# A change to a kernel

A Trainium2 kernel in Tile. Each change is traced through the code before it is run; then its result is given, and at the end why.

## The inputs

From the reference program:

~~~python
D_MODEL = 1024
BATCH = 1
SEQ = 256
DEPTH = 2
GRID_W = 64
CTX_LEN = 256
HEAD_DIM = 64
FOURIER_GROUPS = 4
FOURIER_GROUP_CH = 64
FOURIER_W = FOURIER_GROUPS * FOURIER_GROUP_CH
G_HEADS = 8
G_KV = 2
G_GROUP = G_HEADS // G_KV
W_HEADS = 4
W_KV = 2
W_GROUP = W_HEADS // W_KV
WINDOW = 128
Q_BLOCK = 128
N_BRANCH = 3
SPLIT_SIZES = (FOURIER_W,
               G_HEADS * HEAD_DIM, G_KV * HEAD_DIM, G_KV * HEAD_DIM,
               W_HEADS * HEAD_DIM, W_KV * HEAD_DIM, W_KV * HEAD_DIM,
               N_BRANCH * D_MODEL)
IN_W = sum(SPLIT_SIZES)
ROPE_THETA = 10000.0
N_EXPERTS = 16
CAPACITY_FACTOR = 2
EXPERT_FF = D_MODEL
EPS = 1e-6
NEG_INF = -1e30
MEM_LEN = 256
RMS_EPS = 1e-6
ROPE_THETA_2 = 500000.0
ROPE_FRACTION = 4
MOBA_HEADS = 6
MOBA_DIM = 64
MOBA_BLOCK = 256
MOBA_TOPK = 3
MOBA_Q_BLOCK = 64
DIFF_HEADS = 4
DIFF_QK_DIM = 32
DIFF_V_DIM = 64
SB_HEADS = 6
SB_DIM = 64
XATTN_HEADS = 4
XATTN_DIM = 128
MOBA_W = MOBA_HEADS * MOBA_DIM
SB_W = SB_HEADS * SB_DIM
def setup_inputs(seed=0):
    out = dict(first_inputs(seed))
    for name, value in second_inputs(seed + 1).items():
        if name != "x":
            out[name + "_2"] = value
    return out
def setup_inputs(seed=0):
    import zlib
    import numpy as np
    out = dict(_drawn_inputs(seed))
    spreads = {}
    factors = {'b_ada': 3.779,
     'norm1_g': 4.07,
     'q_norm_g': 8.0,
     'k_norm_g': 8.0,
     'sink': 8.0,
     'norm2_g': 2.988,
     'attn_norm_g_2': 3.559,
     'diff_lambda_q1_2': 4.236,
     'diff_lambda_k1_2': 4.689,
     'diff_head_norm_g_2': 8.0,
     'xattn_norm_g_2': 8.0,
     'mem_norm_g_2': 8.0,
     'final_norm_g_2': 2.734}
    for name, (base, spread) in spreads.items():
        noise = np.random.default_rng([zlib.crc32(name.encode()), seed]).standard_normal(out[name].shape)
        drawn = base * np.exp(spread * noise) if base else spread * noise
        out[name] = __import__('jax').numpy.asarray(drawn.astype(out[name].dtype))
    for name, factor in factors.items():
        out[name] = (out[name] * factor).astype(out[name].dtype)
    return out
~~~

## The kernel

This version passes the check below. Parts that the changes do not touch are left out, as marked.

~~~python
import heapq
import math
from contextlib import ExitStack
import numpy as np
import concourse.bacc as bacc
import concourse.bass as bass
import concourse.tile as tile
from concourse import mybir
from concourse.bass_utils import run_bass_kernel_spmd
F32 = mybir.dt.float32
F32R = mybir.dt.float32r
BF16 = mybir.dt.bfloat16
# ... lines 13 to 16 left out
D = 1024
# ... lines 18 to 32 left out
BUFS = {"W": (2048, 4), "HH": (2048, 1), "HL": (2048, 1), "OH": (2048, 1), "OL": (2048, 1), "Z0": (2048, 1), "Z1": (2048, 1),
        "QA": (2048, 1), "QB": (1024, 1), "KX": (2048, 1), "KC": (2048, 1), "G0": (2048, 1), "G1": (2048, 1), "XC": (2048, 1),
        "DFT": (2048, 1), "S4": (1024, 3), "S2": (512, 5), "wh": (512, 3), "wl": (512, 3), "gb": (1024, 1),
# ... lines 36 to 40 left out
PSUM_TAGS = ("lin", "aux", "acc")
O_LF, O_GQ, O_GK, O_GV, O_WQ, O_WK, O_WV, O_GATE = 0, 256, 768, 896, 1024, 1280, 1408, 1536
def constants():
# ... lines 44 to 55 left out
    inv = (np.float32(10000.0) ** (-np.arange(0, 32, 2, dtype=np.float32) / np.float32(32))).astype(np.float32)
# ... lines 57 to 70 left out
    i16 = (np.float32(1.0) / (np.float32(500000.0) ** (np.arange(0, 16, 2, dtype=np.float32) / np.float32(16)))).astype(np.float32)
    i8 = (np.float32(1.0) / (np.float32(500000.0) ** (np.arange(0, 8, 2, dtype=np.float32) / np.float32(8)))).astype(np.float32)
# ... lines 73 to 81 left out
def extras(f):
    def cols(a):
        return a.reshape(-1, 128).T
    def rows(*a):
        return np.broadcast_to(np.concatenate([v.reshape(-1) for v in a]), (128, sum(v.size for v in a)))
# ... lines 87 to 93 left out
def reduction_pieces():
# ... lines 95 to 98 left out
    for _ in range(8):
        p = round(rest / lsb) * lsb
        M.append(float(p))
        rest, lsb = rest - p, lsb / 128
    rest, lsb = two_pi, Fraction(2) ** -9
    for _ in range(3):
        p = round(rest / lsb) * lsb
        Q.append(float(p))
        rest, lsb = rest - p, lsb / 4096
    return M, Q
class Buffer:
    def __init__(self, make, row=0, after=None):
        self.make, self.row, self.after = make, row, after
        self.tile = None
        self.seen, self.ops = [], []
    def get(self):
        if self.tile is None:
            self.tile = self.make()
        return self.tile
class View:
    def __init__(self, buf, ap):
        self.buf, self.ap = buf, ap
        self.shape, self.dtype = tuple(ap.shape), ap.dtype
# ... lines 122 to 125 left out
    def bitcast(self, dt):
        return View(self.buf, self.ap.bitcast(dt))
    def unsqueeze(self, i):
        return View(self.buf, self.ap.unsqueeze(i))
    def to_broadcast(self, shape):
        return View(self.buf, self.ap.to_broadcast(shape))
    def resolve(self):
        t = self.buf.get()
        if t.dtype != self.dtype:
            t = t.bitcast(self.dtype)
        return bass.AP(t.tensor, self.ap.offset, self.ap.ap)
class Plan:
    UNITS = ("tensor", "scalar", "vector", "gpsimd", "sync")
    class Unit:
        def __init__(self, plan, u, eng):
            self.plan, self.u, self.eng = plan, u, eng
# ... lines 142 to 154 stand in the diff
        row = v.buf.row
        if not row:
            return 0, 128, 1
        ap = v.ap
        key = (row, ap.offset, ap.ap)
        if key not in self.masks:
# ... lines 161 to 164 left out
            while dims and dims[-1][0] <= 8 * max(run, 1):
                st, n = dims.pop()
# ... lines 167 to 173 left out
            self.masks[key] = (p0, p0 + ap.ap[0][1], bits)
        return self.masks[key]
    @staticmethod
    def cost(u, name, outs, ins, kw):
        o = outs[0]
        n = math.prod(o.shape[1:])
# ... lines 180 to 207 stand in the diff
        i = len(self.ops)
        deps = set()
        for write, group in ((False, ins), (True, outs)):
            for v in group:
                if not isinstance(v, View):
                    continue
                p0, p1, bits = self.where(v)
                keep, found = [], False
                for e in v.buf.seen:
                    j, q0, q1, m, wr = e
                    hit = (write or wr) and q0 < p1 and p0 < q1 and m & bits
                    if hit and j != i:
                        deps.add(j)
                        found = True
                        if write and p0 <= q0 and q1 <= p1 and not m & ~bits:
                            continue
                    keep.append(e)
                keep.append((i, p0, p1, bits, write))
                v.buf.seen = keep
                if not found and v.buf.after is not None:
                    deps.update(v.buf.after.ops)
                v.buf.ops.append(i)
        deps.discard(i)
        if u == 1 and name == "activation":
            f = kw.get("func", args[2] if len(args) > 2 else None)
            g = self.GROUPS.get(f)
            if g:
                cur, ops, last = self.group
                if cur is None or g == cur or (g == "x" and cur in "tl") or (cur == "x" and g in "tl"):
                    self.group[0] = g if cur in (None, "x") else cur
                else:
# ... lines 239 to 291 stand in the diff
                if est[j] < end + lat:
# ... lines 293 to 300 stand in the diff
        back = [[] for _ in range(n)]
        for j in range(n):
            for i, lat in succ[j]:
# ... lines 304 to 326 stand in the diff
        return a.resolve() if isinstance(a, View) else a
class Net:
    def __init__(self, tc, A, out, ctx, dbg=None, stop=None):
        self.tc, self.nc, self.A, self.out = tc, Plan(tc.nc), A, out
        self.dbg, self.stop = dbg or {}, stop
        self.sp = ctx.enter_context(tc.tile_pool(name="g", bufs=1))
        self.pp = ctx.enter_context(tc.tile_pool(name="pp", bufs=1, space=bass.MemoryType.PSUM))
        self.bufs, self.turn = {}, {}
# ... lines 335 to 341 stand in the diff
            return self.slot(SHARED[tag][i % len(SHARED[tag])])
        n, count = BUFS[tag]
        i = self.turn.get(tag, 0)
        self.turn[tag] = i + 1
        psum = tag in PSUM_TAGS
        key = f"{tag}{i % count}"
        old = self.bufs.get(key)
        if old is None or tag in MIXED:
            pool, name = self.pp if psum else self.sp, f"{key}_{i}"
            old = self.bufs[key] = Buffer(lambda: pool.tile([128, n], F32, name=name, tag=key), 0 if psum else n, old)
        return View(old, bass.AP(self.A["consts"].tensor, 0, [[n, 128], [1, n]]))
    def t(self, shape, dt, tag):
        n = math.prod(shape[1:])
        v = self.slot(tag)[:shape[0], :n]
        if dt != F32:
            v = v.bitcast(dt)
        if len(shape) > 2:
            k = "abcde"[:len(shape) - 1]
            v = v.rearrange("p (%s) -> p %s" % (" ".join(k), " ".join(k)), **dict(zip(k, shape[1:])))
        return v
    def persist(self, shape, dt, name):
        t = self.sp.tile(shape, dt, name=name, tag=name)
        return View(Buffer(lambda: t, math.prod(shape[1:])), t)
# ... lines 365 to 372 left out
    def dump(self, key, src, idx):
        if key in self.dbg:
            self.nc.sync.dma_start(self.dbg[key][idx], src)
# ... lines 376 to 383 left out
        return v
    def step(self, n=None):
        for _ in range(self.bgrate if n is None else n):
            if self.bg:
# ... lines 388 to 408 stand in the diff
                if kc // 4 not in slots:
# ... lines 410 to 417 stand in the diff
        ws = self.split_stream(src, blocks, K, order)
        for n0 in blocks:
            ps = [self.lin_ps() for _ in range(2)]
            for kc in order:
                wh, wl = next(ws)
                for t in range(2):
                    s = slice(t * 128, t * 128 + 128)
                    self.mm3(ps[t], hi[:, kc, s], lo[:, kc, s], wh, wl, kc == order[0], kc == order[-1])
            for t in range(2):
                evac(t, n0 - c0, ps[t])
    def linear_T(self, hi, lo, src, c0, evac, K=8):
        nc = self.nc
        ps = [self.lin_ps() for _ in range(2)]
        ws = self.split_stream(src, [c0], K, list(range(K)))
        for kc in range(K):
            wh, wl = next(ws)
            for c in range(4):
                o = ps[c // 2][:, (c % 2) * 256:(c % 2) * 256 + 256]
                cs = slice(c * 128, c * 128 + 128)
                st = kc == 0 and c % 2 == 0
                nc.tensor.matmul(o, wh[:, cs], hi[:, kc, :], start=st, stop=False, skip_group_check=True)
                nc.tensor.matmul(o, wl[:, cs], hi[:, kc, :], start=False, stop=False, skip_group_check=True)
# ... lines 440 to 452 stand in the diff
        nc.gpsimd.tensor_scalar(out=r, in0=ssq, scalar1=1.0 / width, scalar2=EPS, op0=ALU.mult, op1=ALU.add)
        nc.gpsimd.tensor_tensor(out=r, in0=r, in1=self.mhalf[:, :n], op=ALU.pow)
        return r
    def rms(self, x, out):
        nc = self.nc
        for t in range(2):
            ssq = self.small(1, "ssq")
            if out[t] is x[t]:
# ... lines 461 to 469 left out
    def to_T(self, xn, a, b, hi=None, lo=None, full=None):
        nc = self.nc
        for c2 in range(0, 8, 2):
# ... lines 473 to 477 left out
            for c in range(2):
                ch = c2 + c
                sc = a[:, ch:ch + 1]
                bi = b[:, ch:ch + 1] if b is not None else None
                if hi is not None:
                    if bi is not None:
                        nc.scalar.activation(hi[:, ch, :], v[:, c], AF.Identity, bias=bi, scale=sc)
                    else:
                        nc.scalar.activation(hi[:, ch, :], v[:, c], AF.Copy, scale=sc)
# ... lines 487 to 489 left out
                if hi is None and c == 1:
                    nc.scalar.activation(f, v[:, c], AF.Identity, bias=bi, scale=sc)
                elif bi is not None:
                    nc.vector.tensor_scalar(out=f, in0=v[:, c], scalar1=sc, scalar2=bi, op0=ALU.mult, op1=ALU.add)
                else:
                    nc.vector.tensor_scalar(out=f, in0=v[:, c], scalar1=sc, scalar2=None, op0=ALU.mult)
                if hi is not None:
                    (nc.gpsimd if c else nc.vector).tensor_tensor(out=lo[:, ch, :], in0=f, in1=hi[:, ch, :].bitcast(F32), op=ALU.subtract)
    def split_T(self, src, hi, lo, c4):
        nc = self.nc
        for t in range(2):
# ... lines 501 to 505 left out
            nc.scalar.activation(hi[:, c4:c4 + 4, s], v, AF.Copy)
            nc.vector.tensor_tensor(out=lo[:, c4:c4 + 4, s], in0=v, in1=hi[:, c4:c4 + 4, s].bitcast(F32), op=ALU.subtract)
# ... lines 508 to 512 left out
    def sub_scaled(self, out, f, hi, scale):
        nc = self.nc
        if scale == 1.0:
            nc.vector.tensor_tensor(out=out, in0=f, in1=hi.bitcast(F32), op=ALU.subtract)
        else:
            nc.vector.scalar_tensor_tensor(out=out, in0=f, scalar=scale, in1=hi.bitcast(F32), op0=ALU.mult, op1=ALU.subtract)
    def split_evac(self, hi, lo, ps, scale=1.0):
        self.nc.scalar.activation(hi, ps, AF.Copy, scale=scale)
        self.sub_scaled(lo, ps, hi, scale)
    def sml(self, name, o=0, n=None):
        a, w = SMALL[name]
        return self.small_t[:, a + o:a + o + (w if n is None else n)]
    def setup(self):
        nc, A = self.nc, self.A
# ... lines 527 to 543 left out
        nc.vector.scalar_tensor_tensor(out=ct, in0=ct, scalar=1.0, in1=cc, op0=ALU.add, op1=ALU.mult)
# ... lines 545 to 553 left out
    def setup2(self):
        nc, A = self.nc, self.A
# ... lines 556 to 581 left out
        for i in range(2):
            nc.vector.tensor_tensor(out=lq[:, 2 * i], in0=lq[:, 2 * i], in1=lq[:, 2 * i + 1], op=ALU.mult)
            nc.vector.tensor_reduce(out=dots[:, i], in_=lq[:, 2 * i], axis=AX.X, op=ALU.add)
        nc.scalar.activation(dots, dots, AF.Exp)
        for l in range(2):
            li = self.lam_init(l)
            nc.vector.tensor_tensor(out=self.nlam[:, l:l + 1], in0=dots[:, 1, l:l + 1], in1=dots[:, 0, l:l + 1], op=ALU.subtract)
            nc.vector.tensor_scalar(out=self.nlam[:, l:l + 1], in0=self.nlam[:, l:l + 1], scalar1=-li, scalar2=None, op0=ALU.add)
# ... lines 590 to 598 left out
        def sub(out, src, k, piece):
            stt(out=out, in0=k, scalar=-piece, in1=src, op0=ALU.mult, op1=ALU.add)
        ts(out=k1, in0=ang, scalar1=1.0 / (2 * math.pi * 4096), scalar2=MAGIC, op0=ALU.mult, op1=ALU.add)
        ts(out=k1, in0=k1, scalar1=-MAGIC, scalar2=None, op0=ALU.add)
# ... lines 603 to 606 left out
        ts(out=k2, in0=a3, scalar1=1.0 / (2 * math.pi), scalar2=MAGIC, op0=ALU.mult, op1=ALU.add)
        ts(out=k2, in0=k2, scalar1=-MAGIC, scalar2=None, op0=ALU.add)
# ... lines 609 to 616 left out
        nc.vector.tensor_tensor(out=r, in0=r, in1=a3, op=ALU.add)
        PI = 3.1415925
        ts(out=k1, in0=r, scalar1=math.pi / 2, scalar2=None, op0=ALU.add)
        ts(out=k2, in0=k1, scalar1=math.pi, scalar2=None, op0=ALU.is_gt)
        sub(k1, k1, k2, 2 * math.pi)
# ... lines 622 to 631 left out
    @staticmethod
    def lam_init(l):
        return 0.8 - 0.6 * math.exp(-0.3 * l)
    def ada_units(self, l, rs):
# ... lines 636 to 638 left out
        for r in rs:
            box = {}
            def unit(r=r, k=0, box=box):
                if k == 0:
                    box["ps"] = self.acc_ps()
# ... lines 644 to 650 left out
            units += [lambda unit=unit, k=k: unit(k=k) for k in range(8)]
        return units
    def ada_finish(self, l, r, ps):
        nc = self.nc
        ev = self.t([128, 512], F32, "S2")
        nc.scalar.activation(ev, ps, AF.Copy)
        pt = self.aux_ps()
        v = pt.rearrange("p (i w) -> p i w", i=4)
        for i in range(4):
            nc.tensor.transpose(v[:, i], ev[:, i * 128:i * 128 + 128], self.ident)
        mod = self.modT[l]
        bcol = self.sml("b_ada", 48 * l, 48)
        for s in range(2):
# ... lines 664 to 666 left out
            nc.vector.tensor_tensor(out=o, in0=i0, in1=b, op=ALU.add)
        for s in range(2):
            if r == 0:
                nc.vector.scalar_tensor_tensor(out=self.A1[l][:, 0, s, :], in0=mod[:, 8:16, s], scalar=1.0,
                                               in1=self.sml("norm1_g", 8 * l, 8), op0=ALU.add, op1=ALU.mult)
                nc.vector.tensor_copy(self.B1[l][:, 0, s, :], mod[:, 0:8, s])
            if r == 2:
                nc.vector.scalar_tensor_tensor(out=self.A1[l][:, 1, s, :], in0=mod[:, 32:40, s], scalar=1.0,
                                               in1=self.sml("norm2_g", 8 * l, 8), op0=ALU.add, op1=ALU.mult)
                nc.vector.tensor_copy(self.B1[l][:, 1, s, :], mod[:, 24:32, s])
    def gate_bcast(self, l, s, first, tag="gb", scale=1.0):
        nc = self.nc
        g = self.t([128, D], F32, tag)
        for h in range(2):
# ... lines 681 to 685 left out
            nc.scalar.activation(g[:, h * 512:h * 512 + 512], ps, AF.Copy, scale=scale)
# ... lines 687 to 707 left out
    def rope_apply(self, out, z, ct, st, H):
# ... lines 709 to 717 left out
        nc.vector.tensor_tensor(out=out, in0=out, in1=t2, op=ALU.add)
    def head_rstd(self, z, H, d=64):
# ... lines 720 to 723 left out
        nc.vector.tensor_reduce(out=ss, in_=sq.rearrange("p (h d) -> p h d", h=H), axis=AX.X, op=ALU.add)
        return self.rstd(ss, H, d)
    def stack_q(self, qf, H, dst, t, scale=1.0):
        nc = self.nc
        hl = self.t([128, H, 2, 64], F32R, "S4")
        nc.scalar.activation(hl[:, :, 0, :], qf, AF.Copy, scale=scale)
        self.sub_scaled(hl[:, :, 1, :], qf, hl[:, :, 0, :], scale)
        f = hl.rearrange("p h a d -> p h (a d)")
        for h0 in range(0, H, 4):
# ... lines 733 to 736 left out
            self.evac(dst[:, h0:h0 + n, t * 128:t * 128 + 128], ps[:, :n * 128].rearrange("p (h c) -> p h c", h=n))
    def stack_k(self, kf, dsts, t):
        nc = self.nc
        H = kf.shape[1]
        for hs in range(0, H, 4):
            m = min(4, H - hs)
            hl = self.t([128, m, 4, 64], F32R, "S4")
            for j in range(2):
                nc.scalar.activation(hl[:, :, j, :], kf[:, hs:hs + m], AF.Copy)
            for j in range(2):
                nc.vector.tensor_tensor(out=hl[:, :, 2 + j, :], in0=kf[:, hs:hs + m], in1=hl[:, :, j, :].bitcast(F32), op=ALU.subtract)
            f = hl.rearrange("p h a b -> p h (a b)").rearrange("p h (a c) -> p h a c", a=2)
            for h0, n, ap in dsts:
                if not hs <= h0 < hs + m:
                    continue
# ... lines 752 to 756 left out
                self.evac(ap[:, :, :, t * 128:t * 128 + 128], ps[:, :n * 256].rearrange("p (h a c) -> p h a c", h=n, a=2))
    def softmax_tile(self, ps, width, out, sink=None):
# ... lines 759 to 761 left out
        if sink is not None:
# ... lines 763 to 766 left out
        nc.scalar.activation(out, ps, AF.Exp, bias=nm, scale=1.0, accum_out=rs)
        if sink is not None:
# ... lines 769 to 771 left out
            nc.vector.tensor_tensor(out=rs2, in0=rs, in1=es, op=ALU.add)
# ... lines 773 to 776 left out
    def pipeline(self, stages, n, gap):
        last = max(lag for _, lag in stages)
# ... lines 779 to 782 left out
    def attention(self, l, qA, qB, kTs, Vs, oh, ol):
# ... lines 784 to 786 left out
        st = {}
        def kv_of(h):
            return h // 4 if h < 8 else 2 + (h - 8) // 2
        def scores(i):
            h, qt = i // 2, i % 2
            win = h >= 8
            kv = kv_of(h)
# ... lines 794 to 796 left out
            for j in range(nk):
                o = ps[:, j * 256:j * 256 + 256]
                lastm = mask and j == 1
                nc.tensor.matmul(o, q, kTs[j][:, kv, 0, :], start=j == 0, stop=False, skip_group_check=True)
                nc.tensor.matmul(o, q, kTs[j][:, kv, 1, :], start=False, stop=not lastm, skip_group_check=True)
# ... lines 802 to 812 left out
        def transposes(i):
# ... lines 814 to 816 left out
            P, PT = st.pop(i), st["PT", h]
            tp = self.aux_ps()
            for kc in range(2 * nk):
                nc.tensor.transpose(tp[:, kc * 128:kc * 128 + 128], P[:, kc * 128:kc * 128 + 128], self.ident)
            self.evac(PT[:, :, qt * 128:qt * 128 + 128], tp[:, :W].rearrange("p (k c) -> p k c", k=2 * nk))
        def values(i):
            if i % 4 != 3:
                return
            hp = i // 4
            po = self.aux_ps()
            for kc in range(2 * nk):
                for j in range(2):
                    h = 2 * hp + j
                    nc.tensor.matmul(po[64 * j:64 * j + 64, 0:256], Vs[kc // 2][:, kc % 2, kv_of(h), :], st["PT", h][:, kc, :],
                                     start=kc == 0, stop=kc == 2 * nk - 1, skip_group_check=True)
            self.split_evac(oh[:, 2 + hp, :], ol[:, 2 + hp, :], po[:, 0:256])
        self.pipeline(((scores, 0), (transposes, 2), (values, 3)), 24, 1300)
    def fourier(self, z, oh, ol):
        nc = self.nc
        ys = []
        for c in range(2):
# ... lines 838 to 841 left out
            self.evac(y, ps)
            ys.append(y)
# ... lines 844 to 848 left out
    def heads_prep(self, l, s, cols, t, kT, V, qA, qB):
# ... lines 850 to 854 left out
        if qA is not None:
# ... lines 856 to 866 left out
        if qA is None:
# ... lines 868 to 881 left out
    def context_kv(self, hi, lo, z):
        w_in = self.A["w_in"][1]
        ps = [self.lin_ps() for _ in range(2)]
        for kk in range(0, 8, 4):
            wt = self.wslot().rearrange("p (k c) -> p k c", k=4)
            for j, c0 in enumerate((O_GK, O_WK)):
# ... lines 888 to 902 stand in the diff
                return zt[:, o:o + H * 64].rearrange("p (h d) -> p h d", h=H)
            self.heads_prep(l, s, cols, t, kT, V, qA, qB)
        self.fourier(z, oh, ol)
        if s:
# ... lines 907 to 909 left out
    def dense(self, l, s, x, hi, lo, z, front=None):
        nc, A = self.nc, self.A
        w_in = A["w_in"][l]
        self.qkv(l, hi, lo, z)
        if front is not None:
# ... lines 915 to 924 left out
        def gates(todo):
            for i, (b, n) in enumerate(todo):
# ... lines 927 to 931 left out
                def ev(t, n0, ps, g=g):
                    nc.scalar.activation(g[:, t], ps, AF.Tanh, scale=0.5)
                self.linear(hi, lo, w_in, O_GATE + b * D + n * 512, 512, ev)
# ... lines 935 to 937 left out
        def branches(n):
# ... lines 939 to 943 left out
            ks = [(0, 0, wf[:, 0]), (0, 1, wf[:, 1])] + [(1, 2 + k, wg[:, k]) for k in range(4)] + [(2, 6, wf[:, 2]), (2, 7, wf[:, 3])]
            ps = None
            for i, (b, kc, w) in enumerate(ks):
                first = i == 0 or ks[i - 1][0] != b
# ... lines 948 to 954 stand in the diff
                if last:
                    for t in range(2):
                        gsl, msl = gts[b, n][:, t], m[t][:, nsl]
                        o = gsl if b else msl
                        nc.vector.scalar_tensor_tensor(out=o, in0=gsl, scalar=1.0, in1=ps[t], op0=ALU.add, op1=ALU.mult)
                        if b:
                            (nc.vector if b == 2 else nc.gpsimd).tensor_tensor(out=msl, in0=msl, in1=gsl, op=ALU.add)
# ... lines 962 to 969 left out
        def evx(t, n0, ps):
            tmp = self.t([128, 512], F32, "S2")
            nc.vector.tensor_tensor(out=tmp, in0=ps, in1=g1[:, n0:n0 + 512], op=ALU.mult)
            (nc.vector if n0 else nc.gpsimd).tensor_tensor(out=x[t][:, n0:n0 + 512], in0=x[t][:, n0:n0 + 512], in1=tmp, op=ALU.add)
        self.linear(mh, ml, A["w_out"][l], 0, 1024, evx)
    def route(self, l, s, x, xtags, htag):
# ... lines 976 to 994 left out
        ps = self.aux_ps()
# ... lines 996 to 1007 left out
        nc.vector.tensor_tensor_scan(out=pos[:, 0], data0=pos[:, 1], data1=sel, initial=0.0, op0=ALU.mult, op1=ALU.add)
        nc.vector.tensor_tensor(out=w0, in0=pos[:, 0], in1=sel, op=ALU.mult)
        ps = self.aux_ps()
# ... lines 1011 to 1013 left out
    def moe(self, l, streams, mid=None):
        nc, A = self.nc, self.A
# ... lines 1016 to 1025 left out
        def gather(g):
            xg = self.t([128, 8, 4, TK], F32, ("HH", "HL")[g % 2] if S == 2 else "S4")
            for i, (x, s, xn, aff, code, pm, pt) in enumerate(streams):
                for c4 in range(0, 8, 4):
# ... lines 1030 to 1034 left out
                    for c in range(4):
# ... lines 1036 to 1041 left out
                        else:
                            nc.vector.tensor_scalar(out=o, in0=src, scalar1=av, scalar2=bv, op0=ALU.mult, op1=ALU.add)
            return xg
        tws, g2 = [], []
        def choice_weights():
            for i, (x, s, xn, aff, code, pm, pt) in enumerate(streams):
                pst = self.aux_ps()
                pas = []
                for t in range(2):
# ... lines 1051 to 1053 left out
                    pas.append(pa.rearrange("p e c -> p (e c)"))
# ... lines 1055 to 1060 left out
                tws.append(tw)
                for t in range(2):
# ... lines 1063 to 1065 left out
                    self.evac(pt[:, :, t * 128:t * 128 + 128], pst.rearrange("p (g c) -> p g c", g=4))
                g2.append(self.gate_bcast(l, s, 40, ("gb", "QB")[i]))
        def scatter(g, Y):
            for i in reversed(range(S)):
                x, s, xn, aff, code, pm, pt = streams[i]
                twc = tws[i][:, g:g + 1]
                for n in range(2):
                    sl = slice(n * 512, n * 512 + 512)
                    yh = self.t([128, 512], F32R, "wh")
                    yl = self.t([128, 512], F32R, "wl")
                    y = Y[i][:, sl]
                    nc.vector.scalar_tensor_tensor(out=y, in0=y, scalar=twc, in1=g2[i][:, sl], op0=ALU.mult, op1=ALU.mult)
                    nc.scalar.activation(yh, y, AF.Copy)
                    nc.vector.tensor_tensor(out=yl, in0=y, in1=yh.bitcast(F32), op=ALU.subtract)
                    for t in range(2):
# ... lines 1081 to 1084 left out
                        nc.vector.tensor_tensor(out=x[t][:, sl], in0=ps, in1=x[t][:, sl], op=ALU.add)
        def mm(src, stat):
            ps = self.lin_ps()
            for kk in range(0, 8, 2):
                w = self.wload(src, kk, 2, 0, 1024)
                for k in range(2):
                    kc = kk + k
                    for j in range(NG):
                        nc.tensor.matmul(ps[j * TK:(j + 1) * TK, :CW], stat(kc), w[:, k, j * CW:(j + 1) * CW],
                                         start=kc == 0, stop=kc == 7, skip_group_check=True)
# ... lines 1095 to 1099 left out
        for g in range(4):
            xg = xgs.pop(g)
            Y = [self.t([128, D], F32, "S4") for i in range(S)] if S == 2 else [yb[:, g % 2]]
            for e4 in range(4):
# ... lines 1104 to 1115 left out
                ptr = self.aux_ps()
                for c in range(NI):
                    nc.tensor.transpose(ptr[:, c * 128:c * 128 + 128], sil[:, c * 128:c * 128 + 128], self.ident)
                hT = self.t([128, 8, TK], F32, "S2")
                self.evac(hT.rearrange("p (j c) t -> p c j t", j=NG),
                          ptr[:, :CW].rearrange("p (c j t) -> p c j t", c=NI, j=NG))
                py = mm(A["w_down_e"][l, e], lambda k: hT[:, k, :])
                for j in range(NG):
                    for i in range(S):
                        self.evac(Y[i][e4 * 32:e4 * 32 + 32, j * CW:(j + 1) * CW], py[j * TK + i * 32:j * TK + i * 32 + 32, :CW])
                if e == 8 and mid is not None:
# ... lines 1127 to 1133 left out
    def memory(self):
        nc, A = self.nc, self.A
        m = self.t([128, 2, D], F32, "G0")
        nc.sync.dma_start(m, A["mem_2"][0].rearrange("(t p) c -> p t c", p=128))
        mt = [m[:, t] for t in range(2)]
        n = self.t([128, 2, D], F32, "G1")
        mn = self.rms(mt, [n[:, t] for t in range(2)])
        for l in range(2):
            hi, lo = self.hilo(*(("HH", "HL"), ("OH", "QA"))[l])
# ... lines 1143 to 1149 stand in the diff
        xs = self.x
        self.routed = {}
        self.bg, self.bgrate = self.ada_units(0, (0,)), 2
        self.memory()
        self.flush()
# ... lines 1155 to 1160 left out
        hi, lo = self.hilo("HH", "HL")
# ... lines 1162 to 1164 left out
        hi, lo = self.hilo("HH", "HL")
# ... lines 1166 to 1173 left out
        kc = self.t([128, 2, D], F32, "KC")
        xnc = self.rms(self.xc, [kc[:, t] for t in range(2)])
# ... lines 1176 to 1187 left out
        hi, lo = self.hilo("HH", "HL")
# ... lines 1189 to 1212 left out
    def final_norm(self, x, gain, dst=None):
# ... lines 1214 to 1216 left out
        for t in range(2):
# ... lines 1218 to 1221 left out
            o = x[t] if dst is None else junk
            nc.vector.scalar_tensor_tensor(out=o, in0=x[t], scalar=r, in1=g, op0=ALU.mult, op1=ALU.mult)
            if dst is not None:
# ... lines 1225 to 1227 left out
    def silu(self, g):
        nc = self.nc
        e = self.t([128, 384], F32, "S2")[:, :g.shape[1]]
        nc.scalar.activation(e, g, AF.Tanh, scale=0.5)
        nc.vector.scalar_tensor_tensor(out=g, in0=e, scalar=1.0, in1=g, op0=ALU.add, op1=ALU.mult)
    def partial_rope(self, z, cs, t, H, w):
# ... lines 1234 to 1241 left out
        nc.vector.tensor_tensor(out=z[:, :, 0:w], in0=t1, in1=t2, op=ALU.add)
    def causal_P(self, ps, first=None):
# ... lines 1244 to 1255 left out
        ps = self.aux_ps()
# ... lines 1257 to 1264 left out
    def causal_T(self, P):
# ... lines 1266 to 1270 left out
        self.evac(PT, tp[:, :384])
# ... lines 1272 to 1286 left out
    def gated_out(self, h, po, z, mg, o0):
        if h not in (3, 5):
            return
        a, b = (0, 4) if h == 3 else (4, 6)
        for t in range(2):
# ... lines 1292 to 1298 stand in the diff
        for t in range(2):
            v = z[t][:, 0:768].rearrange("p (h d) -> p h d", h=12)
            self.partial_rope(v, self.cs16, t, 12, 16)
            self.stack_q(v[:, 0:6], 6, qT, t, 0.125)
            self.stack_k(v[:, 6:12], kd, t)
        for t in range(2):
            self.silu(z[t][:, 1152:1536])
        st = {}
# ... lines 1307 to 1313 left out
            st[h] = self.causal_T(st[h])
        def values(h):
            if h % 4 == 0:
                st["po"] = self.po_ps()
            self.pv3(st.pop(h), lambda kc: z[kc][:, 768 + h * 64:832 + h * 64], st["po"], h % 4 * 64)
# ... lines 1319 to 1325 stand in the diff
        kT = self.t([128, 8, 256], F32R, "OL")
        sc = 32 ** -0.5
        for t in range(2):
            v = z[t][:, 0:512].rearrange("p (h d) -> p h d", h=16)
            self.partial_rope(v, self.cs8, t, 16, 8)
            for isk, dst in ((0, qT), (1, kT)):
# ... lines 1332 to 1334 left out
                for j in range(2):
                    a = j if isk else 2 * j
                    b = 2 + j if isk else 2 * j + 1
                    nc.scalar.activation(hl[:, :, a, :], src, AF.Copy, scale=s_)
                    self.sub_scaled(hl[:, :, b, :], src, hl[:, :, a, :], s_)
                f = hl.rearrange("p h a d -> p h (a d)")
                for h0 in range(0, 8, 4):
# ... lines 1342 to 1344 left out
                    self.evac(dst[:, h0:h0 + 4, t * 128:t * 128 + 128], ps.rearrange("p (h c) -> p h c", h=4))
# ... lines 1346 to 1350 left out
        st = {}
        def scores(i):
# ... lines 1353 to 1357 left out
            (P1, r1), (P2, r2) = st.pop(i - 1), st.pop(i)
            r2n = self.small(2, "r2n")
            nc.vector.tensor_scalar(out=r2n, in0=r2, scalar1=nl, scalar2=None, op0=ALU.mult)
            for qt, sl in ((0, slice(0, 128)), (1, slice(128, 384))):
                nc.gpsimd.tensor_scalar(out=P1[:, sl], in0=P1[:, sl], scalar1=r1[:, qt:qt + 1], scalar2=0.0, op0=ALU.mult, op1=ALU.add)
                nc.vector.scalar_tensor_tensor(out=P1[:, sl], in0=P2[:, sl], scalar=r2n[:, qt:qt + 1], in1=P1[:, sl], op0=ALU.mult, op1=ALU.add)
# ... lines 1364 to 1367 left out
        def values(i):
            if i == 1:
                st["po"] = self.po_ps()
            if i % 2:
                h = i // 2
                self.pv3(st["P", h], lambda kc: z[kc][:, 512 + h * 64:576 + h * 64], st["po"], h * 64)
        self.pipeline(((scores, 0), (transposes, 2), (values, 3)), 8, 1300)
        po = st["po"]
        for t in range(2):
            o = po[:, t]
            r = self.head_rstd(o, 4)
            g = z[t][:, 768:1024].rearrange("p (h d) -> p h d", h=4)
# ... lines 1380 to 1386 stand in the diff
        for t in range(2):
            v = z[t][:, 0:768].rearrange("p (h d) -> p h d", h=12)
            self.stack_q(v[:, 0:6], 6, qT, t, 0.125)
            self.stack_k(v[:, 6:12], kd, t)
        for t in range(2):
# ... lines 1392 to 1394 left out
        st = {}
        def scores(h):
# ... lines 1397 to 1407 left out
            nc.vector.scalar_tensor_tensor(out=lb, in0=zz, scalar=0.0, in1=e, op0=ALU.min, op1=ALU.subtract)
            nc.vector.tensor_tensor(out=e, in0=lb, in1=zz, op=ALU.subtract)
# ... lines 1410 to 1412 left out
            nc.scalar.activation(L[:, 0], e, AF.Copy)
            nc.vector.tensor_tensor(out=L[:, 1], in0=e, in1=L[:, 0].bitcast(F32), op=ALU.subtract)
            st[h] = lb, L
        def sums(h):
# ... lines 1417 to 1423 left out
            nc.vector.tensor_tensor(out=lb, in0=pb[:, 0:384], in1=lb, op=ALU.add)
# ... lines 1425 to 1427 left out
        def values(h):
            if h % 4 == 0:
                st["po"] = self.po_ps()
            self.pv3(st.pop(h)[0], lambda kc: z[kc][:, 768 + h * 64:832 + h * 64], st["po"], h % 4 * 64)
            self.gated_out(h, st["po"], z, mg, 640)
        self.pipeline(((scores, 0), (sums, 1), (values, 2)), 6, 2600)
    def add_evac(self, t, n0, ps):
        sl = slice(n0, n0 + 512)
        self.nc.vector.tensor_tensor(out=self.x[t][:, sl], in0=ps, in1=self.x[t][:, sl], op=ALU.add)
    def xattn(self, l):
        nc, A = self.nc, self.A
        hi, lo = self.hilo("HH", "HL")
        self.norm2(self.sml("xattn_norm_g_2", 8 * l, 8), hi, lo)
        kx, vx = self.kv[l]
# ... lines 1442 to 1444 left out
        st = {}
# ... lines 1446 to 1461 left out
        def transposes(h):
# ... lines 1463 to 1465 left out
            for qt in range(2):
                for kc in range(2):
                    nc.tensor.transpose(tv[:, kc, qt], P[:, qt, kc * 128:kc * 128 + 128], self.ident)
            PT = self.t([128, 2, 256], F32, "S4")
            self.evac(PT.rearrange("p k c -> p (k c)"), tp)
            st[h] = PT
        def values(h):
            PT = st.pop(h)
            po = self.aux_ps()
            for kc in range(2):
                nc.tensor.matmul(po[:, 0:256], vx[:, kc, h * 128:h * 128 + 128], PT[:, kc, :], start=kc == 0, stop=kc == 1)
            self.split_evac(ox[:, 0, h, :], ox[:, 1, h, :], po[:, 0:256])
        self.pipeline(((scores, 0), (transposes, 1), (values, 2)), 4, 1300)
        self.linear(ox[:, 0], ox[:, 1], A["w_xo_2"][l], 0, 1024, self.add_evac, K=4)
    def second(self):
        nc, A = self.nc, self.A
        self.kv = {}
        self.final_norm(self.x, A["final_g"])
        for l in range(2):
# ... lines 1485 to 1487 left out
            nc.sync.dma_start(kf.rearrange("p h c -> p (h c)"), A["kv"][l][:, 0:1024])
            nc.sync.dma_start(vx.rearrange("p a c -> p (a c)"), A["kv"][l][:, 1024:2048])
            nc.scalar.activation(kx[:, 0], kf, AF.Copy)
            nc.vector.tensor_tensor(out=kx[:, 1], in0=kf, in1=kx[:, 0].bitcast(F32), op=ALU.subtract)
            self.kv[l] = (kx, vx)
            hi, lo = self.hilo("HH", "HL")
            self.norm2(self.sml("attn_norm_g_2", 8 * l, 8), hi, lo)
            w_in = A["w_in_2"][l]
# ... lines 1496 to 1498 left out
            self.stick_in(hi, lo, w_in, zs)
            zd = [self.t([128, 1024], F32, "G%d" % t) for t in range(2)]
            self.diff_in(hi, lo, w_in, zd)
            self.stick(zs, mg)
            zm = self.z_tiles(1536)
            self.moba_in(hi, lo, w_in, zm)
# ... lines 1505 to 1509 left out
            self.linear(mh, ml, A["w_out_2"][l], 0, 1024, self.add_evac, order=[4, 5, 6, 7, 0, 1, 2, 3])
# ... lines 1511 to 1516 left out
def build(nc, A, out, dbg=None, stop=None):
    with ExitStack() as ctx:
        tc = ctx.enter_context(tile.TileContext(nc))
        net = Net(tc, A, out, ctx, dbg, stop)
        kv = nc.dram_tensor("kv", (2, 128, 2048), F32, kind="Internal").ap()
        A["kv"] = View(Buffer(lambda: kv), kv)
# ... lines 1523 to 1529 left out
def kernel(**inputs):
    nc = bacc.Bacc("TRN2", target_bir_lowering=False, num_devices=1)
    feed = {k: np.asarray(v) for k, v in inputs.items()}
    feed.update(extras(feed))
    A = {k: nc.dram_tensor(k, v.shape, mybir.dt.from_np(v.dtype), kind="ExternalInput").ap() for k, v in feed.items()}
# ... lines 1535 to 1539 left out
~~~

## The check

Each version is built for the chip and then run in the instruction-level simulator with its race detector on. The run must end, and the outputs must be finite and agree with the reference within bounds. A version can fail by a data race, a semaphore race, a deadlock, NaN or inf, wrong values, a read of memory that it has not written, or a refusal by the build. The simulator fills memory that was never written with NaN and refuses most reads of bytes that still belong to an earlier tile. Tile gives a tile its slot at its first write; tiles of one tag take their slots in the order in which the code first writes them, while other ready work may be reordered; a deadlock over slots is found when the kernel is built. The race detector takes semaphore waits and drains, with what follows from them, as order. Queue order serves between TensorE's matmuls and transposes, except in the row-tile case below; on another engine it does not order a compute instruction's write after an earlier compute instruction's read, whatever the distance. It also counts as data races, when nothing orders them, two engines on one PSUM bank and 32-partition quadrant, reads included; two matmuls from different row tiles of one tiling mode into one bank and quadrant; and two Pool instructions in which different Q7 cores both read or both write the same 16 partitions, the cores being counted from each operand's start partition. A wait on an engine's compute instruction covers its earlier compute instructions. Most reads of SBUF or PSUM bytes last written under another tensor's name are refused, padding included.

## Change 1, to the kernel above

~~~diff
--- before.py
+++ after.py
@@ -142,13 +142,13 @@
         def __getattr__(self, name):
             fn = getattr(self.eng, name)
             def call(*args, **kw):
-                self.plan.add(self.u, name, fn, args, kw)
+                self.plan.add([(self.u, name, fn, args, kw)])
             return call
     def __init__(self, nc):
         self.bass = nc
         for u, name in enumerate(self.UNITS):
             setattr(self, name, Plan.Unit(self, u, getattr(nc, name)))
-        self.ops, self.unit, self.dur, self.lat, self.pred = [], [], [], [], []
+        self.ops, self.alts, self.lat, self.pred = [], [], [], []
         self.masks = {}
         self.group = [None, [], []]
     def where(self, v):
@@ -180,28 +180,28 @@
         psum = any(isinstance(a, View) and not a.buf.row for a in ins + outs)
         if u == 0:
             if name == "transpose":
-                return 2 * math.prod(ins[0].shape[:1]) / 2.4, 150
+                return 2 * ins[0].shape[0] / 2.4
             mov = ins[1]
             t = (4 if mov.dtype == F32 else 1) * math.prod(mov.shape[1:]) / 2.4
-            if mov.dtype == F32 and o.shape[0] <= 64:
-                t /= 128 // o.shape[0]
-            return t, 150
+            return t * o.shape[0] / 128 if mov.dtype == F32 and o.shape[0] <= 64 else t
         if u == 1:
-            ptr = sum(1 for a in ins[1:]) + len(outs) - 1
-            return (52 if psum else 93) + 0.833 * n + 93 * ptr, 130
+            return (52 if psum else 93) + 0.833 * n + 93 * (len(ins) + len(outs) - 2)
         if u == 2:
             n = max([n] + [math.prod(a.shape[1:]) for a in ins])
             if name == "reciprocal":
-                return 75 + 6.3 * (n - 1), 130
+                return 75 + 6.3 * (n - 1)
             fast = name in ("tensor_scalar", "tensor_copy", "memset") and not psum
-            return 65 + (0.52 if fast else 1.04) * n + 60 * sum(1 for a in ins[1:] if tuple(a.shape[1:]) == (1,)), 130
+            return 65 + (0.52 if fast else 1.04) * n + 60 * sum(1 for a in ins[1:] if tuple(a.shape[1:]) == (1,))
         if u == 3:
             if kw.get("op") == ALU.pow:
-                return 390 + 77 * n, 130
-            return 140 + (2.13 if name == "tensor_tensor" else 4 if name == "tensor_copy" else 1.0) * n, 130
-        return max(60.0, math.prod(o.shape) / 89.4), 2000
+                return 390 + 77 * n
+            return 140 + (2.13 if name == "tensor_tensor" else 4 if name == "tensor_copy" else 1.0) * n
+        return max(60.0, math.prod(o.shape) / 89.4)
     GROUPS = {AF.Tanh: "t", AF.Ln: "l", AF.Silu: "s", AF.Sin: "n", AF.Exp: "x"}
-    def add(self, u, name, fn, args, kw):
+    def either(self, *calls):
+        self.add([(self.UNITS.index(u), name, getattr(getattr(self.bass, u), name), args, kw) for u, name, args, kw in calls])
+    def add(self, calls):
+        u, name, fn, args, kw = calls[0]
         aps = [(k, a) for k, a in [(i, a) for i, a in enumerate(args)] + list(kw.items()) if isinstance(a, (View, bass.AP))]
         outs = [a for k, a in aps if k in ("out", "accum_out") or (k == 0 and "out" not in kw)]
         ins = [a for k, a in aps if not any(a is o for o in outs)]
@@ -239,53 +239,59 @@
                     self.group = [g, [], ops]
                 self.group[1].append(i)
                 deps.update(self.group[2])
-        d, lat = self.cost(u, name, outs, ins, kw)
-        self.ops.append((fn, args, kw))
-        self.unit.append(u)
-        self.dur.append(d)
-        self.lat.append(lat)
+        self.alts.append({c[0]: self.cost(c[0], c[1], outs, ins, c[4]) for c in calls})
+        self.ops.append({c[0]: c[2:] for c in calls})
+        self.lat.append(2000 if u == 4 else 150 if u == 0 else 130)
         self.pred.append(sorted(deps))
     def graph(self):
         n = len(self.ops)
         succ = [[] for _ in range(n)]
         for i in range(n):
             for j in self.pred[i]:
-                w = 0 if self.unit[i] == self.unit[j] == 0 else self.lat[j]
-                succ[j].append((i, w + (1300 if self.unit[i] == 4 else 0)))
+                w = 0 if 0 in self.alts[i] and 0 in self.alts[j] else self.lat[j]
+                succ[j].append((i, w + (1300 if 4 in self.alts[i] else 0)))
         return succ
-    def run_list(self, succ, prio):
-        n = len(self.ops)
+    @staticmethod
+    def run_list(succ, alts, prio):
+        n = len(alts)
         need = [0] * n
         for js in succ:
             for j, _ in js:
                 need[j] += 1
         est = [0.0] * n
         start = [0.0] * n
+        unit = [-1] * n
         free = [0.0] * 5
         avail = [[] for _ in range(5)]
         wait = [[] for _ in range(5)]
+        push, pop = heapq.heappush, heapq.heappop
         for i in range(n):
             if need[i] == 0:
-                heapq.heappush(wait[self.unit[i]], (0.0, i))
+                for u in alts[i]:
+                    push(wait[u], (0.0, i))
         left = n
         while left:
             bt, bu = None, -1
             for u in range(5):
-                if avail[u]:
-                    t = free[u]
-                elif wait[u]:
-                    t = max(free[u], wait[u][0][0])
-                else:
-                    continue
-                if bt is None or t < bt:
+                a, w = avail[u], wait[u]
+                while a and unit[a[0][1]] >= 0:
+                    pop(a)
+                while w and unit[w[0][1]] >= 0:
+                    pop(w)
+                t = free[u] if a else max(free[u], w[0][0]) if w else None
+                if t is not None and (bt is None or t < bt):
                     bt, bu = t, u
             w, a = wait[bu], avail[bu]
             while w and w[0][0] <= bt:
-                i = heapq.heappop(w)[1]
-                heapq.heappush(a, (prio[i], i))
-            i = heapq.heappop(a)[1]
-            start[i] = bt
-            end = bt + self.dur[i]
+                i = pop(w)[1]
+                if unit[i] < 0:
+                    push(a, (prio[i], i))
+            i = pop(a)[1]
+            al = alts[i]
+            end = bt + al[bu]
+            if len(al) > 1 and any(v != bu and max(free[v], bt) + d < end for v, d in al.items()):
+                continue
+            start[i], unit[i] = bt, bu
             free[bu] = end
             left -= 1
             for j, lat in succ[i]:
@@ -293,8 +299,9 @@
                     est[j] = end + lat
                 need[j] -= 1
                 if need[j] == 0:
-                    heapq.heappush(wait[self.unit[j]], (est[j], j))
-        return start
+                    for u in alts[j]:
+                        push(wait[u], (est[j], j))
+        return start, unit
     def order(self, rounds=8):
         n = len(self.ops)
         succ = self.graph()
@@ -304,23 +311,25 @@
                 back[i].append((j, lat))
         prio = [0.0] * n
         for i in range(n - 1, -1, -1):
-            prio[i] = -self.dur[i] + min((prio[j] - lat for j, lat in succ[i]), default=0.0)
+            prio[i] = -min(self.alts[i].values()) + min((prio[j] - lat for j, lat in succ[i]), default=0.0)
         best = None
         for r in range(rounds):
-            st = self.run_list(succ, prio)
-            end = max(s + d for s, d in zip(st, self.dur))
+            st, un = self.run_list(succ, self.alts, prio)
+            fixed = [{u: a[u]} for a, u in zip(self.alts, un)]
+            fin = [s + f[u] for s, f, u in zip(st, fixed, un)]
+            end = max(fin)
             if best is None or end < best[0]:
-                best = (end, st)
-            self.log(r, end)
-            bk = self.run_list(back, [-(s + d) for s, d in zip(st, self.dur)])
-            prio = [-(s + d) for s, d in zip(bk, self.dur)]
-        return sorted(range(n), key=lambda i: (best[1][i], i)), best
-    def log(self, r, end):
-        pass
+                best = (end, st, un)
+            if self.trace:
+                print("schedule", r, end)
+            bk, _ = self.run_list(back, fixed, [-e for e in fin])
+            prio = [-(s + f[u]) for s, f, u in zip(bk, fixed, un)]
+        return sorted(range(n), key=lambda i: (best[1][i], i)), best[2]
+    trace = False
     def issue(self):
-        order, _ = self.order()
+        order, unit = self.order()
         for i in order:
-            fn, args, kw = self.ops[i]
+            fn, args, kw = self.ops[i][unit[i]]
             fn(*(self.real(a) for a in args), **{k: self.real(a) for k, a in kw.items()})
     @staticmethod
     def real(a):
@@ -335,7 +344,6 @@
         self.wring = ["W"]
         self.wseq = 0
         self.bg, self.bgrate = [], 0
-        self.ev = 0
     def slot(self, tag):
         if tag in SHARED:
             i = self.turn[tag] = self.turn.get(tag, -1) + 1
@@ -388,21 +396,20 @@
                 self.bg.pop(0)()
     def flush(self):
         self.step(len(self.bg))
-    def wsplit(self, w, i):
-        nc = self.nc
+    def wsplit(self, w):
         wh = self.t([128, 512], F32R, "wh")
         wl = self.t([128, 512], F32R, "wl")
-        nc.scalar.activation(wh, w, AF.Copy)
-        eng = nc.gpsimd if i % 4 == 0 else nc.vector
-        eng.tensor_tensor(out=wl, in0=w, in1=wh.bitcast(F32), op=ALU.subtract)
+        self.copy(wh, w)
+        self.nc.vector.tensor_tensor(out=wl, in0=w, in1=wh.bitcast(F32), op=ALU.subtract)
         return wh, wl
+    def copy(self, out, x):
+        self.nc.either(("scalar", "activation", (out, x, AF.Copy), {}), ("vector", "tensor_copy", (out, x), {}))
     def mm3(self, o, xh, xl, wh, wl, first, last):
         nc = self.nc
         nc.tensor.matmul(o, xh, wh, start=first, stop=False)
         nc.tensor.matmul(o, xh, wl, start=False, stop=False)
         nc.tensor.matmul(o, xl, wh, start=False, stop=last)
     def split_stream(self, src, blocks, K, order):
-        i = 0
         for c0 in blocks:
             slots = {}
             for kc in order:
@@ -410,8 +417,7 @@
                     k0 = kc // 4 * 4
                     slots[kc // 4] = self.wload(src, k0, min(4, K - k0), c0, 512)
                     self.step()
-                i += 1
-                yield self.wsplit(slots[kc // 4][:, kc % 4], i)
+                yield self.wsplit(slots[kc // 4][:, kc % 4])
     def linear(self, hi, lo, src, c0, ncols, evac, K=8, order=None):
         order = order or list(range(K))
         blocks = list(range(c0, c0 + ncols, 512))
@@ -440,13 +446,8 @@
                 nc.tensor.matmul(o, wh[:, cs], lo[:, kc, :], start=False, stop=kc == K - 1, skip_group_check=True)
         for c in range(4):
             evac(c, ps[c // 2][:, (c % 2) * 256:(c % 2) * 256 + 256])
-    def evac(self, out, ps, i=None):
-        nc = self.nc
-        self.ev += 1
-        if (self.ev if i is None else i) % 2 == 0:
-            nc.scalar.activation(out, ps, AF.Copy)
-        else:
-            nc.vector.tensor_copy(out, ps)
+    def evac(self, out, ps):
+        self.copy(out, ps)
     def rstd(self, ssq, n, width):
         nc = self.nc
         r = self.small(n, "rstd")
@@ -888,15 +889,15 @@
                 self.nc.sync.dma_start(wt[:, :, j * 256:j * 256 + 256],
                                        w_in[kk * 128:kk * 128 + 512, c0:c0 + 256].rearrange("(k p) c -> p k c", p=128))
             for k in range(4):
-                wh, wl = self.wsplit(wt[:, k], k)
+                wh, wl = self.wsplit(wt[:, k])
                 kc = kk + k
                 for t in range(2):
                     s = slice(t * 128, t * 128 + 128)
                     self.mm3(ps[t], hi[:, kc, s], lo[:, kc, s], wh, wl, kc == 0, kc == 7)
         for t in range(2):
-            self.evac(z[t], ps[t], t)
+            self.evac(z[t], ps[t])
     def qkv(self, l, hi, lo, z):
-        return self.linear(hi, lo, self.A["w_in"][l], 0, 1536, lambda t, n0, ps: self.evac(z[t][:, n0:n0 + 512], ps, t))
+        return self.linear(hi, lo, self.A["w_in"][l], 0, 1536, lambda t, n0, ps: self.evac(z[t][:, n0:n0 + 512], ps))
     def prep_and_attend(self, l, s, z, kT, V, qA, qB, oh, ol):
         for t in range(2):
             def cols(o, H, zt=z[t]):
@@ -948,7 +949,7 @@
                 last = i == 7 or ks[i + 1][0] != b
                 if first:
                     ps = [self.lin_ps() for _ in range(2)]
-                wh, wl = self.wsplit(w, i)
+                wh, wl = self.wsplit(w)
                 for t in range(2):
                     sl = slice(t * 128, t * 128 + 128)
                     self.mm3(ps[t], oh[:, kc, sl], ol[:, kc, sl], wh, wl, first, last)
@@ -1143,7 +1144,7 @@
             self.to_T(mn, self.sml("mem_norm_g_2", 8 * l, 8), None, hi, lo)
             kv = self.t([128, 2048], F32, ("KC", "KX")[l])
             self.linear_T(hi, lo, A["w_xkv_2"][l], 0, lambda c, ps: self.evac(kv[:, c * 256:c * 256 + 256], ps))
-            self.linear(hi, lo, A["w_xkv_2"][l], 512, 512, lambda t, n0, ps: self.evac(kv[:, 1024 + t * 512:1536 + t * 512], ps, t))
+            self.linear(hi, lo, A["w_xkv_2"][l], 512, 512, lambda t, n0, ps: self.evac(kv[:, 1024 + t * 512:1536 + t * 512], ps))
             nc.sync.dma_start(A["kv"][l], kv)
     def first(self):
         nc, A = self.nc, self.A
@@ -1292,7 +1293,7 @@
             self.nc.vector.scalar_tensor_tensor(out=mg[t][:, o0 + a * 64:o0 + b * 64], in0=po[:, t, :(b - a) * 64], scalar=0.5,
                                                 in1=z[t][:, 1152 + a * 64:1152 + b * 64], op0=ALU.mult, op1=ALU.mult)
     def moba_in(self, hi, lo, w_in, z):
-        return self.linear(hi, lo, w_in, 0, 1536, lambda t, n0, ps: self.evac(z[t][:, n0:n0 + 512], ps, t))
+        return self.linear(hi, lo, w_in, 0, 1536, lambda t, n0, ps: self.evac(z[t][:, n0:n0 + 512], ps))
     def moba(self, z, mg):
         nc = self.nc
         qT, kT, kd = self.six_heads()
@@ -1319,7 +1320,7 @@
             self.gated_out(h, st["po"], z, mg, 0)
         self.pipeline(((scores, 0), (transposes, 2), (values, 3)), 6, 1300)
     def diff_in(self, hi, lo, w_in, z):
-        return self.linear(hi, lo, w_in, 1536, 1024, lambda t, n0, ps: self.evac(z[t][:, n0:n0 + 512], ps, t))
+        return self.linear(hi, lo, w_in, 1536, 1024, lambda t, n0, ps: self.evac(z[t][:, n0:n0 + 512], ps))
     def diff(self, l, z, mg):
         nc = self.nc
         qT = self.t([128, 8, 256], F32R, "OH")
@@ -1380,7 +1381,7 @@
             nc.gpsimd.tensor_tensor(out=g, in0=g, in1=r.unsqueeze(2).to_broadcast([128, 4, 64]), op=ALU.mult)
             nc.vector.tensor_tensor(out=mg[t][:, 384:640], in0=o, in1=z[t][:, 768:1024], op=ALU.mult)
     def stick_in(self, hi, lo, w_in, z):
-        return self.linear(hi, lo, w_in, 2560, 1536, lambda t, n0, ps: self.evac(z[t][:, n0:n0 + 512], ps, t))
+        return self.linear(hi, lo, w_in, 2560, 1536, lambda t, n0, ps: self.evac(z[t][:, n0:n0 + 512], ps))
     def stick(self, z, mg):
         nc = self.nc
         qT, kT, kd = self.six_heads()
~~~

### Trace

1. Hunks in order, no judgement.
 - `Unit.call` passes `plan.add` a one-entry list of calls. `__init__` replaces `unit` and `dur` with `alts`.
 - `cost` returns a duration only. `either` and `add(calls)` record one op with one or two possible engines.
 - `graph` and `run_list` read `alts`. An op with two engines sits in both engines' heaps, and the engine is fixed when the op is placed.
 - `order` and `issue` sort by `start` and call the chosen engine's function.
 - `self.ev` goes. `wsplit` drops its index: `wh` comes from `copy` (ScalarE or VectorE), and `wl` is always on VectorE.
 - `evac` becomes `copy`. Call sites in `split_stream`, `context_kv`, `qkv`, `branches`, `memory`, `moba_in`, `diff_in` and `stick_in` lose their index. Shapes, tags and banks stay.

2. Is the record in `add` sound for two calls? `calls[0]` is the ScalarE form, with args `(out, x, AF.Copy)`. Position 0 is the output, `x` is the only input, and `AF.Copy` is no View. The VectorE form has the same two views, so dependencies are shared. `GROUPS.get(AF.Copy)` is None, so no table group is touched. `self.ops` holds `c[2:]`, that is (fn, args, kw), and `issue` unpacks three. This closes.

3. Costs. A ScalarE copy has one input and one output, so `len(ins) + len(outs) - 2` is 0. An SBUF copy of 512 costs 93+426=519 on ScalarE and 65+266=331 on VectorE. A PSUM copy of 512 costs 478 and 597. The latencies 2000, 150 and 130 match the old ones.

4. Are the operands legal on VectorE? `tensor_copy` from fp32 `w` to F32R `wh` is SBUF to SBUF. VectorE already writes F32R tiles (`wl`, `lo`), and the old `evac` already sent PSUM to F32R through `tensor_copy`. `wl` is computed from the `wh` actually written, whichever engine wrote it. The Trainium skill lets both engines read PSUM at any dtype. GpSimd is not offered as an alternative, so PSUM stays off it.

5. Can `run_list` lose an op? A skip at engine b needs `max(free[v], bt) + d_v < bt + d_b`. Since the max is at least `bt`, this forces d_v < d_b. Only the slower engine skips, and the faster one never does, so every op stays in one heap. Stale heap tops are popped, and `if unit[i] < 0` filters new ones. No empty pop follows.

6. Does every op still start at or after its `est`? In the old loop, anything in `avail[u]` had `est <= bt`, and a placement always followed with `free[u] = bt + dur`. So `t = free[u]` was late enough for what remained. In the new loop, the `continue` comes after the drain `while w and w[0][0] <= bt` and before `free[bu] = end`. If the engine was idle, `bt` is the head's `est`, above `free[bu]`. Every op with that same `est` has moved to `a`. One is dropped by the skip, and the others remain while `free[bu]` is still old.

7. The next trip computes `t = free[u] if a`, the old value, which is smaller than `est`. That engine wins the minimum, and the remaining op gets `start[i] = bt` in the past. Nothing compares it with `est[i]`. The question is whether exact ties occur and whether the start can fall before a predecessor's start.

8. Ties are built in. In `moe` the copies `self.evac(Y[i][...], py[...])` for j, i all read one `py`. `where` returns `0, 128, 1` for PSUM, so each depends on the last matmul into `py` and has `est` = end+150. If NG=2 and S=2 (their definitions are left out) there are four copies of 512. Name the common `est` T.

9. Run one case. Let VectorE be idle since T-2000 and ScalarE be busy until T+60. VectorE is picked at T and drains all four. It pops e0: its own end is T+597, and ScalarE's is T+60+478=T+538, so it skips. `a` holds e1..e3 and `free[2]`=T-2000. Next trip `bt`=T-2000. e1 ends at T-1403, ScalarE still gives T+538, so e1 is placed with start T-2000. e2 follows at T-1403 and e3 at T-806.

10. The last matmul into `py` started near T-150-427=T-577. `sorted(range(n), key=lambda i: (best[1][i], i))` therefore issues e1, e2 and e3 before it, and e1 before several. Tile orders by the order in which the code writes instructions, so the semaphores then protect the wrong order. The copies take a partial or earlier `py` into `Y`, and finite wrong numbers go through the scatter into `x`.

11. The other direction: three first `wsplit` copies of a freshly loaded W, with free `wh` slots, tie at DMA end+2000. ScalarE skips the first (519 against 331), and the next can be placed at its old `free[1]`. That falls before the DMA's start only after about 4.9 µs of idleness (2932+2000), with VectorE finishing more than 188 ns after ScalarE's last end. This is plausible early on, and would read an unfilled or stale W.

12. Harmless ties exist too. At a block end, `evac` t=1 and a `wsplit` tie, but ScalarE has just finished evac t=0 at about T-162, later than the last matmul's start at T-363. So a misordering needs idleness longer than the predecessor's length plus its latency.

13. Does a later stage catch it? The backward run uses `fixed` with one engine each, so it never skips, but it only sets `prio`. `order` keeps the smallest `end` of 8 rounds, and a start in the past can only help a schedule look shorter. No printed line checks the sorted order against `pred`.

14. Weighing. Engine legality, dependency recording and heap completeness hold. The fault is the `continue` that leaves tied ops in `avail` with `free` unchanged. Its occurrence depends on the timeline, but `py`, `linear_T` and first-split ties are numerous. The likeliest form is an evacuation issued ahead of its matmuls, giving wrong values; a read of an unfilled tile is second. Neither is certain, because the tie must meet a long idle gap. The forecast is wrong values, with a real chance that no tie in the chosen schedule crosses a predecessor's start.

Verdict before the run: it gives wrong values (chance of passing: 46 in 100).

### Result

The version read memory that it had not written, or went out of bounds.

~~~text
RuntimeError: Attempt to read data for sbuf tensor W3_3_186 (id: 50) accessed memory that's uninitialized
~~~

## Trying a fix

Step 11 found this fault. `W3_3` is the fourth tile of tag `W`, key `W3`; a `wsplit` copy likely reads it before its first load. The `continue` leaves `free[bu]` below `bt`, so the next tied copy starts before its `est`. The idle time must be recorded before that skip.

~~~diff
--- before.py
+++ after.py
@@ -290,4 +290,5 @@
             al = alts[i]
             end = bt + al[bu]
+            free[bu] = bt
             if len(al) > 1 and any(v != bu and max(free[v], bt) + d < end for v, d in al.items()):
                 continue
~~~

Each op left in `avail[bu]` had `est <= bt`, and `free[bu]` now never lies below that `bt`, so every start respects `est` and the sorted order respects `pred`. The chosen `bt` never falls, so other comparisons keep their meaning, and a placement still overwrites `free[bu]` with `end`. The skip and the two-engine choice stay. What remains is risk from a new schedule: a slot deadlock, or a race that the first error hid. Chance of passing: 88 in 100.

The patched version passed the check.

The pass agrees with step 11: with `free[bu]` raised, no unwritten `W` bytes were read. It does not name the reader; the `wsplit` copy rests partly on left-out lines. The patch cures the fault, and a chip run was not made. It adds no dependency and keeps the two-engine choice, giving up only starts earlier than `bt`. The single-engine backward run never takes this skip, so no second place needs mending.

## Why change 1 failed

The deciding rule is the scheduler's own: a start must not precede `est`, because `issue` emits in order of start. Before the change every drain of `wait[bu]` ended in a placement that moved the engine's time to at least `bt`. On a chip the fault would do harm too: Tile derives dependencies from the order in which accesses are traced, so a read traced before its load gets no wait on it and takes old SBUF bytes.

The trace in hindsight. Steps 6 and 7 found the real fault, and step 11 reached the form that the run met: a split that "would read an unfilled or stale W". The error is in the ranking of step 14, "giving wrong values; a read of an unfilled tile is second", which followed the misplaced evacuation in `moe` of step 10.

The printed code gave reason to rank them the other way. Step 11's 4.9 µs is right, and it called the gap plausible early on, but step 14 did not carry that into its ranking. `free = [0.0] * 5` and the waits for DMAs make long idle gaps natural at the start, when each W slot is still in its first use. A read moved ahead of that first load meets unwritten memory, and the check stops there, before any comparison of values.

No run showed the `moe` ordering of step 10. The patched version rules out that form as well, since it needs the same start before `est`.

To carry over. When a list scheduler gains a path that declines an op, check that the engine's clock advances to the time at which ready ops were drained, or that each start is otherwise held to its `est`. If neither holds, look first at first-use loads with idle engines, where a read moved early meets unwritten memory.
